# A change to a kernel

A Trainium2 kernel in Tile. Each change is traced through the code before it is run; then its result is given, and at the end why.

## The inputs

From the reference program:

~~~python
D_MODEL = 1024
BATCH = 1
SEQ = 512
DEPTH = 1
HEAD_DIM = 64
SSD_HEADS = 16
SSD_GROUPS = 2
SSD_STATE = 128
SSD_CONV = 4
SSD_CHUNK = 128
SSD_WIDTH = SSD_HEADS * HEAD_DIM
SSD_BC_WIDTH = SSD_GROUPS * SSD_STATE
SSD_XBC_WIDTH = SSD_WIDTH + 2 * SSD_BC_WIDTH
FOX_HEADS = 16
FOX_WIDTH = FOX_HEADS * HEAD_DIM
Q_BLOCK = 128
MIX_WIDTH = SSD_WIDTH + FOX_WIDTH
D_FF = 2816
FFN_CONV = 3
NORM_EPS = 1e-6
Z_END = SSD_WIDTH
XBC_END = Z_END + SSD_XBC_WIDTH
DT_END = XBC_END + SSD_HEADS
Q_END = DT_END + FOX_WIDTH
K_END = Q_END + FOX_WIDTH
V_END = K_END + FOX_WIDTH
IN_COLS = V_END + FOX_HEADS
PLE_DIM = 256
EPS = 1e-6
RET_HEADS = 4
RET_DK = 128
RET_DV = 128
RET_CHUNK = 128
SWA_HEADS = 8
SWA_KV_HEADS = 2
SWA_GROUP = SWA_HEADS // SWA_KV_HEADS
SWA_HD = 64
WINDOW = 128
N_GROUPS = 4
EXPERTS_PER_GROUP = 8
N_EXPERTS = N_GROUPS * EXPERTS_PER_GROUP
EXPERT_FF = 256
TOP_K = 2
RET_QK = RET_HEADS * RET_DK
RET_V = RET_HEADS * RET_DV
SWA_Q = SWA_HEADS * SWA_HD
def setup_inputs(seed=0):
    out = dict(first_inputs(seed))
    for name, value in second_inputs(seed + 1).items():
        if name != "x":
            out[name + "_2"] = value
    return out
def setup_inputs(seed=0):
    import zlib
    import numpy as np
    out = dict(_drawn_inputs(seed))
    spreads = {}
    factors = {'fox_q_norm_w': 6.348,
     'fox_k_norm_w': 5.681,
     'ffn_conv_b': 2.714,
     'mix_norm_g_2': 3.065,
     'ret_gn_g_2': 5.331,
     'ret_gn_b_2': 5.211,
     'q_norm_g_2': 8.0,
     'k_norm_g_2': 6.74,
     'attn_sinks_2': 115.165,
     'ffn_norm_g_2': 2.806,
     'b_router_group_2': 18.085,
     'b_router_expert_2': 6.475,
     'ple_gate_norm_g_2': 38.424,
     'ple_norm_g_2': 125.081}
    for name, (base, spread) in spreads.items():
        noise = np.random.default_rng([zlib.crc32(name.encode()), seed]).standard_normal(out[name].shape)
        drawn = base * np.exp(spread * noise) if base else spread * noise
        out[name] = jnp.asarray(drawn.astype(out[name].dtype))
    for name, factor in factors.items():
        out[name] = (out[name] * factor).astype(out[name].dtype)
    return out
~~~

## The kernel

This version passes the check below. Parts that the changes do not touch are left out, as marked.

~~~python
import math
from contextlib import ExitStack, contextmanager, nullcontext
import numpy as np
import concourse.bass as bass
import concourse.tile as tile
from concourse import mybir
F32 = mybir.dt.float32
F32R = mybir.dt.float32r
BF16 = mybir.dt.bfloat16
I32 = mybir.dt.int32
AF = mybir.ActivationFunctionType
OP = mybir.AluOpType
AX = mybir.AxisListType
PSUM = bass.MemoryType.PSUM
DRAM = bass.MemoryType.DRAM
T = 512
NT = 4
D = 1024
KB = 8
EPS = 1e-6
# ... lines 21 to 23 left out
DFF = 2816
FF_TILES = 22
FF_HALF = 11
RQ0, RK0, RV0, RG0, SQ0, SK0, SV0, GR0, GS0 = 0, 512, 1024, 1536, 2048, 2560, 2688, 2816, 3840
N_EXP = 32
SLOTS = 64
RING = (2, 3)
# ... lines 31 to 37 stand in the diff
    k, f = w.shape
    return np.ascontiguousarray(w.reshape(k // 128, 128, f // 128, 128).transpose(2, 1, 0, 3).reshape(f // 128, 128, k))
def _tiles_b(w, n=256):
    k, f = w.shape
    return np.ascontiguousarray(w.reshape(k // 128, 128, f // n, n).transpose(2, 1, 0, 3).reshape(f // n, 128, k // 128 * n))
def _constants():
    c = {}
# ... lines 45 to 49 left out
    lg = np.log1p(-np.exp2(-5.0 - np.arange(4)))
    diff = i[None, :] - i[:, None]
    dm = np.where(diff[None] >= 0, np.exp(np.maximum(diff, 0)[None] * lg[:, None, None]), 0.0) * 128 ** -0.5
    c["retmask"] = dm.transpose(1, 0, 2).reshape(128, 512)
    c["retzeta"] = (np.exp((127 - i)[:, None] * lg[None]) * 128 ** -0.5)
    c["retxi"] = np.tile(np.exp((i + 1)[None, :] * lg[:, None]).reshape(1, 512), (128, 1))
# ... lines 56 to 61 left out
    c["eidx"] = np.tile(np.arange(32)[None, :], (128, 1))
# ... lines 63 to 75 left out
def _prepare(inp):
# ... lines 77 to 95 left out
    a["wout2"] = _tiles_b(g["w_out_2"][0])
    gap = np.zeros((D, 4), np.float32)
    a["wr"] = _tiles_b(np.concatenate([g["w_router_group_2"][0], gap, g["w_router_expert_2"][0]], axis=1), 40)[0]
# ... lines 99 to 117 left out
    rows = [
# ... lines 119 to 137 left out
class Chip:
    def __init__(self, tc, ctx, a, dbg=None):
        self.tc, self.nc, self.ctx, self.a = tc, tc.nc, ctx, a
        self.dbg = dbg or (lambda *_: None)
        self.n = 0
        self.const = ctx.enter_context(tc.tile_pool(name="const", bufs=1))
        self.base = ctx.enter_context(tc.tile_pool(name="ring", bufs=1))
        self.use_rings()
        self.engines = "sv"
        self.small = ctx.enter_context(tc.tile_pool(name="small", bufs=2))
        self.psum = ctx.enter_context(tc.tile_pool(name="psum", bufs=1, space=PSUM))
        self.dram = ctx.enter_context(tc.tile_pool(name="dram", bufs=1, space=DRAM))
    def name(self, s):
        self.n += 1
        return f"{s}_{self.n}"
    def acc(self):
        return self.psum.tile([128, 512], F32, name=self.name("acc"), tag="acc", bufs=4)
    def aux(self):
        return self.psum.tile([128, 512], F32, name=self.name("aux"), tag="aux", bufs=4)
    def sm(self, shape, dt=F32, tag=None, bufs=None, pool=None):
        return (pool or self.small).tile(shape, dt, name=self.name(tag), tag=tag, bufs=bufs)
    def split(self, hi, lo, src, engines="sv"):
        nc = self.nc
        if engines[0] == "s":
            nc.scalar.activation(hi, src, AF.Copy)
        else:
            nc.vector.tensor_copy(hi, src)
        (nc.vector if engines[1] == "v" else nc.gpsimd).tensor_tensor(lo, src, hi.bitcast(F32), op=OP.subtract)
    def weights(self, src, engines=None):
        cols = src.shape[-1]
        return self.split_weights(self.fetch(src), engines, cols)
    def fetch(self, src, queue=None):
        raw = self.raw()
        (queue or self.nc.sync).dma_start(raw[:, :src.shape[-1]], src)
        return raw
    def split_weights(self, raw, engines=None, cols=1024):
# ... lines 174 to 176 left out
    def split_tiles(self):
        ring, n = next(self.pairs)
        return tuple(ring.tile([128, 1024], F32R, name=self.name("w" + k), tag="w" + k, bufs=n) for k in "hl")
    def raw(self):
        ring, n = next(self.raws)
        return ring.tile([128, 1024], F32, name=self.name("wr"), tag="wr", bufs=n)
# ... lines 183 to 186 left out
        p = p or self.tc.alloc_tile_pool(name=self.name("ring"), bufs=1)
        self.use_rings(*beside, (p, nr, n))
        return p
    def less_ring(self, p, beside=()):
        self.use_rings(*beside)
        p.release()
    def mm3(self, out, a, b, start, stop):
        mm = self.nc.tensor.matmul
        mm(out, a[0], b[0], start=start, stop=False)
        mm(out, a[0], b[1], start=False, stop=False)
        mm(out, a[1], b[0], start=False, stop=stop)
    def proj_a(self, xt, src, eat):
        k = src.shape[-1] // 128
        ps = self.acc()
        w = self.weights(src)
        for kb in range(k):
# ... lines 203 to 205 left out
    def proj_halves(self, xt, srcs, eat):
        ws = [self.weights(src) for src in srcs]
        ps = [self.acc() for _ in srcs]
# ... lines 209 to 217 left out
    def proj_b(self, xt, src, eat, n=256):
        k = src.shape[-1] // n
        per = 1024 // n
        ws = []
        for k0 in range(0, k, per):
            ws.append(self.weights(src[:, k0 * n:min(k, k0 + per) * n]))
        self.proj_b_loaded(xt, lambda kb: (ws[kb // per], (kb % per) * n), k, eat, n)
    def proj_bt(self, xt, srcs, eat, n=256, raws=()):
# ... lines 226 to 228 left out
        ws = [[self.split_weights(raws.pop(0), "sg") if raws else self.weights(src[:, k0 * n:min(k, k0 + per) * n])
               for k0 in range(0, k, per)] for src in srcs]
        for tp in range(NT // 2):
            ps = [self.acc().rearrange("p (a b) -> p a b", a=2) for _ in srcs]
            for ti in range(2):
                t = 2 * tp + ti
                xb = _block(xt, t)
                for i in range(len(srcs)):
                    for kb in range(k):
                        w, o = ws[i][kb // per], (kb % per) * n
                        self.mm3(ps[i][:, ti], (xb[0][:, kb], xb[1][:, kb]),
                                 (w[0][:, o:o + n], w[1][:, o:o + n]), kb == 0, kb == k - 1)
                    eat(t, i, ps[i][:, ti])
    def proj_b_loaded(self, xt, wsel, k, eat, n=256):
        for tp in range(NT // 2):
            ps = self.acc().rearrange("p (a b) -> p a b", a=2)
            for ti in range(2):
                t = slice((2 * tp + ti) * 128, (2 * tp + ti) * 128 + 128)
                for kb in range(k):
                    w, o = wsel(kb)
# ... lines 249 to 259 stand in the diff
        v.tensor_scalar(y.bitcast(I32), t.bitcast(I32), -1.0, float(0x5F3759DF), op0=OP.mult, op1=OP.add)
        for k in (1.0, -2.0, 16.0):
            if sh == [128, 1]:
                v.scalar_tensor_tensor(t, y, y, ms, op0=OP.mult, op1=OP.mult)
            else:
                v.tensor_tensor(t, y, y, op=OP.mult)
                v.tensor_tensor(t, t, ms, op=OP.mult)
            v.scalar_tensor_tensor(y, t, -3.0 * k * k, y, op0=OP.add, op1=OP.mult)
        v.tensor_scalar(y, y, -1.0 / 8192, None, op0=OP.mult)
        return y
    def row(self, key, pool, tag="row", t=None):
        o, n = ROWS_OFF[key]
        if t is None:
            t = pool.tile([128, n], F32, name=self.name(key), tag=tag, bufs=1)
        self.nc.sync.dma_start(t, self.a["rows"][:, o:o + n].to_broadcast([128, n]))
        return t
    def transpose(self, out, src, rows=128):
        self.nc.tensor.transpose(out, src, self.ident[:rows, :rows])
    def normalize(self, xt_, wrow, out, scratch, n=D):
        nc = self.nc
        ss = self.sm([128, 1], tag="nss")
        nc.scalar.activation(scratch, xt_, AF.Square, accum_out=ss)
# ... lines 282 to 300 left out
    def columns(self):
# ... lines 302 to 304 left out
        self.rows = self.const.tile([128, 108], F32, name="rows")
# ... lines 306 to 313 left out
    return [pool.tile([128, k, T], F32R, name=c.name(tag + s), tag=tag + s, bufs=1) for s in "hl"]
def first_mixer(c, xt, zraws):
    tc, nc, a = c.tc, c.nc, c.a
    v, s, pe = nc.vector, nc.scalar, nc.tensor
    xpool = c.tc.alloc_tile_pool(name="x", bufs=1, side="right")
# ... lines 319 to 329 left out
    ps = c.acc()
    for kb in range(KB):
# ... lines 332 to 335 left out
    ps = c.aux()
# ... lines 337 to 345 left out
    s.activation(u, u, AF.Exp, scale=-1.0)
# ... lines 347 to 364 left out
    ps = c.aux()
# ... lines 366 to 370 left out
        ps = c.aux()
# ... lines 372 to 381 left out
    with tc.tile_pool(name="ssd", bufs=1) as p:
# ... lines 383 to 459 left out
                xd = p.tile([128, 8, 64], F32, name=c.name("xd"), tag="xd", bufs=2)
# ... lines 461 to 484 left out
    c.engines = "sv"
    with tc.tile_pool(name="fox", bufs=1) as p:
# ... lines 487 to 584 left out
    c.engines = "sv"
# ... lines 586 to 588 left out
def add_product(c, x, xt, src, done=None):
    for n in range(2):
        c.proj_b(xt, src(n), residual(c, x, n))
    def eat(t, i, ps):
        o = x[t][:, 512 + i * 256:768 + i * 256]
        c.nc.vector.tensor_tensor(o, ps, o, op=OP.add)
        if i and done:
            done(t)
    c.proj_bt(xt, [src(2), src(3)], eat)
def residual(c, x, n):
    def eat(tp, ps):
        for ti in range(2):
            o = x[2 * tp + ti][:, n * 256:n * 256 + 256]
            c.nc.vector.tensor_tensor(o, ps[:, ti], o, op=OP.add)
    return eat
def resplit(c, xt, src, kbs):
    for kb in kbs:
        c.split(xt[0][:, kb, :], xt[1][:, kb, :], src[:, kb, :])
class Norm:
    def __init__(self, c, x, xt, w, work, tag="xn", bufs=3):
        self.c, self.x, self.xt, self.w = c, x, xt, w
        self.scratch = lambda: c.sm([128, D], tag=tag, bufs=bufs, pool=work)
    def block(self, t):
        xn = self.scratch()
        self.c.normalize(self.x[t], self.w, xn, xn)
        self.c.to_xt(xn, _block(self.xt, t))
def ffn(c, x, xt, follow):
    tc, nc, a = c.tc, c.nc, c.a
    v, s = nc.vector, nc.scalar
    extra = c.more_ring(*EXTRA)
    ring = (extra, *EXTRA)
    more = c.more_ring(0, FFN_SPLIT, beside=[ring])
    with tc.tile_pool(name="ffn", bufs=1) as p:
# ... lines 622 to 652 left out
def second_mixer(c, x, xt, xtp, xpool, extra):
    tc, nc, a = c.tc, c.nc, c.a
    v, s, pe = nc.vector, nc.scalar, nc.tensor
    p0 = tc.alloc_tile_pool(name="mix2", bufs=1)
    xd = c.dram.tile([NT, 128, D], F32, name="xd")
# ... lines 658 to 667 left out
    with tc.tile_pool(name="ret", bufs=1) as p:
# ... lines 669 to 744 left out
    p1 = tc.alloc_tile_pool(name="mix2b", bufs=1)
# ... lines 746 to 748 left out
    with tc.tile_pool(name="swa", bufs=1) as p:
# ... lines 750 to 770 left out
        for src, ss, n, tg in ((kk, kss, 8, "kr"), (q, qss, 32, "qr2")):
# ... lines 772 to 779 left out
        pk = c.aux()
# ... lines 781 to 803 left out
        def values(t, g, pb, nb):
# ... lines 805 to 814 left out
            tmp = p.tile([64, 4, 128], F32, name=c.name("sot"), tag="sot", bufs=1)
# ... lines 816 to 820 left out
        for t in range(NT):
# ... lines 822 to 824 left out
            for g in range(2):
                pb = p.tile([128, 4, 256], F32, name=c.name("spb"), tag="spb", bufs=2)
                nm = c.sm([128, 4], tag="snm")
                den = c.sm([128, 4], tag="sden")
                es = c.sm([128, 4], tag="ses")
                nss = []
                for hh in range(4):
# ... lines 832 to 836 left out
                    v.tensor_tensor_reduce(ns[:, :nk], sc[:, :nk], sbias[:, h * 256 + 256 - nk:h * 256 + 256],
                                           scale=-1.0, scalar=nsink[:, h:h + 1], op0=OP.add, op1=OP.min,
                                           accum_out=nm[:, hh:hh + 1])
                    s.activation(pb[:, hh, :nk], ns[:, :nk], AF.Exp, scale=-1.0, bias=nm[:, hh:hh + 1],
                                 accum_out=den[:, hh:hh + 1])
# ... lines 842 to 858 left out
    with tc.tile_pool(name="merge", bufs=1) as p:
# ... lines 860 to 863 left out
        xr2, xs2 = ([p.tile([128, 4, T], F32R, name=n + k) for k in "hl"] for n in ("xr2", "xs2"))
# ... lines 865 to 875 left out
        for i in range(KB // 2):
            w = c.weights(a["w_swa_o_2"][i])
            for j in range(2):
# ... lines 879 to 881 left out
                ps = c.acc()
                for kb in range(4):
                    o = slice(j * 512 + kb * 128, j * 512 + kb * 128 + 128)
                    c.mm3(ps, (w[0][:, o], w[1][:, o]), (xs2[0][:, kb, :], xs2[1][:, kb, :]), kb == 0, kb == 3)
                v.tensor_tensor(gs[f], gs[f], ps, op=OP.mult)
                v.tensor_tensor(gsum[:, f], gsum[:, f], gs[f], op=OP.add)
        xt = _xt_tiles(c, xtp, "xt")
        resplit(c, xt, gsum, range(KB))
    gp.release()
    p1.release()
    p0.release()
    c.less_ring(extra)
    xpool = tc.alloc_tile_pool(name="x2", bufs=1, side="right")
    x = residual_tiles(c, xpool)
# ... lines 896 to 902 stand in the diff
        self.c, self.rings, self.n = c, [], 0
    def add(self, pool, tag, n):
        self.rings += [(pool, tag, n)] * n
    def tile(self, dt=F32):
        pool, tag, n = self.rings[self.n % len(self.rings)]
        self.n += 1
        return pool.tile([128, 1024], dt, name=self.c.name("wc"), tag=tag, bufs=n)
    def fetch(self, src, queue=None):
        w = self.tile()
# ... lines 912 to 923 stand in the diff
        c, p, r = self.c, self.p, 64 * self.n
        ps = c.acc()
        for kb in range(KB):
            for i in range(self.n):
                c.nc.tensor.matmul(ps[self.half(i)], xg(kb, i), self.wu[kb // 2][i][:, kb % 2 * 512:kb % 2 * 512 + 512],
                                   start=kb == 0, stop=kb == KB - 1)
        self.hid = p.tile([r, 256], F32, name=c.name("hid"), tag="hid", bufs=2)
        c.nc.scalar.activation(self.hid, ps[:r, 0:256], AF.Silu)
        c.nc.vector.tensor_tensor(self.hid, self.hid, ps[:r, 256:512], op=OP.mult)
    def turn(self):
        c, p, r = self.c, self.p, 64 * self.n
        pt = c.aux()
        for j in range(2):
            c.transpose(pt[:, j * r:j * r + r], self.hid[:, j * 128:j * 128 + 128], r)
        self.hT = p.tile([128, 2, r], F32, name=c.name("hT"), tag="hT", bufs=2)
        c.nc.vector.tensor_copy(self.hT, pt[:, :2 * r].rearrange("p (j n) -> p j n", j=2))
    def down(self):
        c, r = self.c, 64 * self.n
        ps = [c.acc() for _ in range(2)]
        for j in range(2):
            for n in range(2):
                for i in range(self.n):
                    c.nc.tensor.matmul(ps[n][self.half(i)], self.hT[:, j, self.half(i)],
                                       self.wd[j][i][:, n * 512:n * 512 + 512], start=j == 0, stop=j == 1)
        c.nc.scalar.activation(self.rows[:, :512], ps[0][:r], AF.Copy)
        c.nc.vector.tensor_copy(self.rows[:, 512:], ps[1][:r])
        return self.rows
def overflow(c, x, routing, slot, wt, extra, pled, out):
# ... lines 952 to 956 left out
    some = nc.values_load(extra[0:1, 1:2], min_val=0, max_val=1, skip_runtime_bounds_check_because="0 or 1")
    wgu, wdn = a["wgu"].rearrange("e p c -> (e p) c"), a["wdn"].rearrange("e p c -> (e p) c")
    with tc.For_i(0, some, 1):
        ring = c.more_ring(2, 5)
# ... lines 961 to 963 left out
        hf = [_hf_tile(c, routing.p, t) for t in range(NT)]
        w = c.row("n_ffn2", p)
        for t in range(NT):
            xi = c.sm([128, D], tag="x3", bufs=1, pool=p)
            nc.sync.dma_start(xi, routing.xd[t])
            xn = c.sm([128, D], tag="x3n", bufs=1, pool=p)
# ... lines 970 to 972 left out
        xt = BlockTiles(c, routing.p)
        ple = p.tile([128, NT, D], F32, name="ople")
        r = []
        for t in range(NT):
            nc.sync.dma_start(ple[:, t], pled[t])
            xn = c.sm([128, D], tag="x3n", bufs=1, pool=p)
            ss = c.sm([128, 1], tag="nss")
# ... lines 980 to 992 left out
def more_rounds(c, p, ring, x, hf, rel, wt, iota, wgu, wdn, rounds):
    tc, nc = c.tc, c.nc
    v, s, pe = nc.vector, nc.scalar, nc.tensor
    chunks = Chunks(c)
    chunks.add(ring, "wr", 2)
    chunks.add(ring, "wh", 5)
    with tc.For_i(0, rounds * N_EXP * SLOTS, N_EXP * SLOTS) as r:
        with tc.For_i(0, N_EXP, 1) as e:
            ohe = p.tile([128, NT, SLOTS], F32R, name="ohe")
            ohw = p.tile([SLOTS, NT, 128], F32, name="ohw")
            for t in range(NT):
                o = p.tile([128, 2, SLOTS], F32, name="ohe0")
                for k in range(2):
                    v.tensor_scalar(o[:, k], iota[:, :SLOTS], rel[:, k, t:t + 1], None, op0=OP.is_equal)
                v.tensor_tensor(ohe[:, t], o[:, 0], o[:, 1], op=OP.add)
                for k in range(2):
                    v.tensor_scalar(o[:, k], o[:, k], wt[:, k, t:t + 1], None, op0=OP.mult)
                v.tensor_tensor(o[:, 0], o[:, 0], o[:, 1], op=OP.add)
                ps = c.aux()
                c.transpose(ps[:SLOTS, :128], o[:, 0])
                s.copy(ohw[:, t], ps[:SLOTS, :128])
            v.tensor_scalar(rel, rel, float(SLOTS), None, op0=OP.subtract)
            xg = p.tile([128, KB, SLOTS], F32, name="xge")
            for kb in range(KB):
                ps = c.aux()
                for t in range(NT):
                    for k in range(2):
                        pe.matmul(ps[:, :SLOTS], hf[t][:, k, kb * 128:kb * 128 + 128], ohe[:, t],
# ... lines 1021 to 1027 stand in the diff
            for t in range(NT):
                for n in range(2):
                    ps = c.acc()
                    ns = slice(n * 512, n * 512 + 512)
                    pe.matmul(ps, ohw[:, t], y[:, ns], start=True, stop=True)
                    v.tensor_tensor(x[t][:, ns], x[t][:, ns], ps, op=OP.add)
def _hf_tile(c, p, t):
    return p.tile([128, 2, D], F32R, name=c.name("hf"), tag=f"hf{t}", bufs=1)
class BlockTiles:
    def __init__(self, c, p):
        self.make = lambda t: _hf_tile(c, p, t).rearrange("p x (k n) -> p x k n", k=KB)
        self.tiles = {}
# ... lines 1040 to 1043 left out
class Routing:
    def __init__(self, c, x):
        tc, nc, a = c.tc, c.nc, c.a
        v = nc.vector
        self.c, self.x = c, x
        self.p = p = tc.alloc_tile_pool(name="moe", bufs=1, side="right")
        self.ring = tc.alloc_tile_pool(name="ring2", bufs=1, side="right")
        self.rp = rp = tc.alloc_tile_pool(name="route", bufs=1, side="right")
        o0 = CONST_OFF["iota64"][0]
        self.cst = p.tile([128, 288], F32, name="cst3")
        nc.sync.dma_start(self.cst, a["const"][:, o0:o0 + 288])
        self.hf = [_hf_tile(c, p, t) for t in range(NT)]
        self.wr = rp.tile([128, KB, 40], F32, name="wr")
        nc.sync.dma_start(self.wr, a["wr"].rearrange("p (k e) -> p k e", k=KB))
        v.tensor_tensor(self.wr, self.wr, c.col("n_ffn2", 0, KB)[:, :, None].to_broadcast([128, KB, 40]), op=OP.mult)
        self.rb = rp.tile([128, 40], F32, name="rb40")
        v.memset(self.rb[:, 4:8], NEG)
# ... lines 1061 to 1067 stand in the diff
        self.onesb = p.tile([128, 128], BF16, name="onesb")
        v.memset(self.onesb, 1.0)
        self.m = [self.sm([NT, 5], f"m{k}") for k in range(2)]
        self.o = [self.sm([NT, 5, 8], f"o{k}") for k in range(2)]
        self.oh = self.sm([2, NT, 4, 8], "oh")
        self.both = self.sm([NT, 32], "rboth", BF16)
# ... lines 1074 to 1118 stand in the diff
            v.tensor_reduce(m, vals, axis=AX.X, op=OP.max)
            v.tensor_tensor(o, vals, m[:, :, :, None].to_broadcast([128, n, 5, 8]), op=OP.is_ge)
            i = sm([5, 8], "ti")
            flat = lambda x: x.rearrange("p t g e -> p (t g) e")
            v.scalar_tensor_tensor(flat(i), eidx[:, None, :8].to_broadcast([128, 5 * n, 8]), 64.0, flat(o),
                                   op0=OP.subtract, op1=OP.mult)
            im = sm([5], "tm")
            v.tensor_reduce(im, i, axis=AX.X, op=OP.min)
            v.tensor_tensor(o, i, im[:, :, :, None].to_broadcast([128, n, 5, 8]), op=OP.is_equal)
            return o
        o = [top(0, self.lg[:, tt])]
        rest = sm([5, 8], "rest")
        v.scalar_tensor_tensor(rest, o[0], -3e38, self.lg[:, tt], op0=OP.mult, op1=OP.add)
        o.append(top(1, rest))
        group = o[0][:, :, 0, 0:4, None].to_broadcast([128, n, 4, 8])
        for k in range(2):
# ... lines 1135 to 1156 stand in the diff
    p, rp, hf, slot, both = routing.p, routing.rp, routing.hf, routing.slot, routing.both
    iota = routing.cst[:, :256]
    xtp.release()
    op = tc.alloc_tile_pool(name="onehot", bufs=1)
    def onehot_tile():
        return op.tile([128, NT, 256], F32R, name=c.name("ohq"), tag="ohq", bufs=1)
    def onehot(oq, t, s4):
        o = op.tile([128, 256], F32, name=c.name("oht"), tag="oht", bufs=1)
        v.tensor_scalar(o, iota, s4[:, 0, t:t + 1], None, op0=OP.is_equal)
        return v.scalar_tensor_tensor(oq[:, t], iota, s4[:, 1, t:t + 1], o, op0=OP.is_equal, op1=OP.add)
    def gather(ps, oq, kbs, ts, whole=()):
        for j, kb in enumerate(kbs):
            ks = slice(kb * 128, kb * 128 + 128)
            for t in ts:
                start, stop = t == 0 and j == 0, t == NT - 1 and j == 1
                if t in whole:
                    pe.matmul(ps[:, j], routing.xn[t][:, ks], oq[:, t].bitcast(F32), start=start, stop=stop)
                    continue
                for k in range(2):
                    pe.matmul(ps[:, j], hf[t][:, k, ks], oq[:, t], start=start and k == 0, stop=stop and k == 1)
    def part(ps):
        return ps.rearrange("p (j n) -> p j n", j=2)
    oq = onehot_tile()
    parts = []
    for t in range(NT):
        onehot(oq, t, slot)
    whole = range(SPLIT, NT)
    for t in range(NT):
        for kb in range(0, KB, 2):
# ... lines 1186 to 1236 stand in the diff
    for k, n in zip("rhl", (RING[0], RING[1], RING[1])):
        chunks.add(c.base, "w" + k, n)
    def slots4(q):
# ... lines 1240 to 1263 stand in the diff
        for t in range(NT):
            o = [p.tile([128, 128], F32, name=c.name("ohw"), tag=tag, bufs=1) for tag in ("ohw", "ohw2")]
            for k in range(2):
                v.tensor_scalar(o[k], iota[:, 128:], s4[:, k, t:t + 1], wt[:, k, t:t + 1], op0=OP.is_equal, op1=OP.mult)
            v.tensor_tensor(o[0], o[0], o[1], op=OP.add)
            ps = c.aux()
            c.transpose(ps[:, :128], o[0])
            v.tensor_scalar(oT[:, t * 128:t * 128 + 128], ps[:, :128], 0.0, None, op0=OP.is_gt)
            v.tensor_reduce(sums[:, t:t + 1], ps[:, :128], axis=AX.X, op=OP.add)
        v.tensor_reduce(w, sums, axis=AX.X, op=OP.add)
    def tail():
        y = last.rows
        xt = BlockTiles(c, moe)
        junk = op.tile([128, D], F32, name="junk", tag="ohq", bufs=1)
        raws, w, pairs, r = [], [], {}, {}
        def fetch(i):
            raws.append(chunks.fetch(a["wpleg"][i // 4][:, i % 4 * 1024:i % 4 * 1024 + 1024], nc.sync if i < 4 else nc.scalar))
        def split(i):
            w.append(gate_weights(c, raws[i], i, [chunks.tile(F32R) for _ in "hl"]))
# ... lines 1283 to 1300 left out
        def end(t):
            for n, ps in enumerate(pairs[t]):
                ns = slice(n * 512, n * 512 + 512)
                v.tensor_tensor(x[t][:, ns], x[t][:, ns], ps, op=OP.add)
        def turn(t):
            c.to_xt(x[t], xt(t))
        def squares(ts):
            ss = c.sm([128, len(ts)], tag="gss")
            for i, t in enumerate(ts):
                s.activation(junk, x[t], AF.Square, accum_out=ss[:, i:i + 1])
            rs = c.rsqrt(ss, 1.0 / D, "gr")
            r.update({t: rs[:, i:i + 1] for i, t in enumerate(ts)})
        def logits(t, n, between=lambda: None):
            ps = c.aux() if n else c.acc()
            gate(c, ps, xt(t), w[4 * n:4 * n + 4], between)
# ... lines 1316 to 1323 stand in the diff
        last.turn()
        split(0)
        last.down()
        for n in range(2):
            half(n)
        pair(0)
        gathered(0, 0, False)
        split(1)
# ... lines 1332 to 1334 left out
        split(2)
        gathered(2, 0, True)
        pair(1)
        turn(0)
        split(3)
# ... lines 1340 to 1347 left out
        ps = {0: logits(0, 0, lambda: turn(1))}
# ... lines 1349 to 1351 left out
        ps[1] = logits(1, 0, lambda: turn(2))
        pair(3)
        end(3)
        split(5)
        ps[2] = logits(2, 0, lambda: turn(3))
        split(6)
        split(7)
# ... lines 1359 to 1362 left out
        ps[3] = logits(3, 0)
        for t in range(2, NT):
            eat(ps[t], t, 0)
        for t in range(NT - 1):
            eat(logits(t, 1), t, 512)
        for o in (0, 256):
# ... lines 1369 to 1383 stand in the diff
            if e == 28:
                late, yh, yl = (chunks.tile(F32R) for _ in range(3))
                ws = p.tile([128, 1], F32, name="wslot")
                turned(late[:, :T], ws)
            if e < COMBINED:
                last.turn()
                if q < 7:
                    dispatch(*nxt, 2 * e4 + 2)
                nc.scalar.dma_start(ydram[e * SLOTS:(e + 2) * SLOTS], last.down())
            if e4 == 2:
                cur = nxt
            if e + 2 == COMBINED:
                yg = [_hf_tile(c, moe, t).bitcast(F32) for t in range(NT)]
                for t in range(NT):
                    for k in range(2):
                        nc.gpsimd.indirect_dma_start(out=yg[t][:, k], out_offset=None, in_=ydram[:, :],
# ... lines 1400 to 1408 stand in the diff
def ple_values(c, p):
    nc, a = c.nc, c.a
    v, s = nc.vector, nc.scalar
    pled = c.dram.tile([NT, 128, D], F32, name="pled")
    w = c.row("n_ple", p)
    hi, lo = (w.rearrange("p (k t) -> p k t", k=2) for w in c.weights(a["pT"]))
    ws = [c.weights(a["wple"][kb]) for kb in range(2)]
    for t in range(NT):
        tb = slice(t * 128, t * 128 + 128)
        o = p.tile([128, D], F32, name=c.name("ple"), tag="ple", bufs=2)
        sq = c.sm([128, 2], tag="pss")
        ss = c.sm([128, 1], tag="pss1")
        for n in range(2):
            ns = slice(n * 512, n * 512 + 512)
            ps = c.acc()
            for kb in range(2):
                c.mm3(ps, (hi[:, kb, tb], lo[:, kb, tb]), (ws[kb][0][:, ns], ws[kb][1][:, ns]), kb == 0, kb == 1)
            s.activation(o[:, ns], ps, AF.Copy)
            s.activation(ps, ps, AF.Square, accum_out=sq[:, n:n + 1])
        v.tensor_reduce(ss, sq, axis=AX.X, op=OP.add)
        r = c.rsqrt(ss, 1.0 / D, "pr")
        nc.gpsimd.tensor_tensor(o, o, w, op=OP.mult)
        s.activation(o, o, AF.Copy, scale=r)
        nc.gpsimd.dma_start(pled[t], o)
    return pled
def gate_weights(c, raw, i, hl=None):
# ... lines 1435 to 1440 left out
def gate(c, ps, xb, w, between=lambda: None, o=0, n=512):
    for kb in range(KB):
# ... lines 1443 to 1446 left out
def gated(c, g, ps, r, x, ple, out, eng=None):
    nc = c.nc
    nc.scalar.activation(g, ps, AF.Sigmoid, scale=r)
# ... lines 1450 to 1452 left out
def emit(tc, a, out, dbg=None, stop=None):
    with ExitStack() as ctx:
# ... lines 1455 to 1457 left out
        x0 = tc.alloc_tile_pool(name="x0", bufs=1, side="right")
# ... lines 1459 to 1467 left out
        xtp = tc.alloc_tile_pool(name="xt", bufs=1)
        xt = _xt_tiles(c, xtp, "xt")
        for t in range(NT):
            xn = c.sm([128, D], tag="xn", bufs=2, pool=x0)
# ... lines 1472 to 1475 left out
        xt = _xt_tiles(c, xtp, "xt")
# ... lines 1477 to 1484 left out
        work = tc.alloc_tile_pool(name="norm", bufs=1, side="right")
        extra = c.more_ring(*EXTRA)
        xf = tc.alloc_tile_pool(name="xf", bufs=1)
        xt = _xt_tiles(c, xf, "xf")
        resplit(c, xt, mixf, range(KB))
        norm = Norm(c, x, _xt_tiles(c, xtp, "xt"), c.row("n_ffn", work), work)
# ... lines 1491 to 1496 left out
        xt, extra = ffn(c, x, norm.xt, lambda: Norm(c, x, _xt_tiles(c, xtp, "xt"), c.row("n_mix2", work), work))
# ... lines 1498 to 1500 left out
        xpool, x, routing, pled = second_mixer(c, x, xt, xtp, xpool, extra)
# ... lines 1502 to 1517 left out
~~~

## The check

Each version is built for the chip and then run in the instruction-level simulator with its race detector on. The run must end, and the outputs must be finite and agree with the reference within bounds. A version can fail by a data race, a semaphore race, a deadlock, NaN or inf, wrong values, a read of memory that it has not written, or a refusal by the build. The simulator fills memory that was never written with NaN and refuses most reads of bytes that still belong to an earlier tile. Tile gives a tile its slot at its first write; tiles of one tag take their slots in the order in which the code first writes them, while other ready work may be reordered; a deadlock over slots is found when the kernel is built.

## Change 1, to the kernel above

~~~diff
--- before.py
+++ after.py
@@ -31,7 +31,8 @@
 EXTRA = (2, 2)
 FFN_SPLIT = 1
 RING2 = 15
-RING3 = 5
+RING3 = 3
+RING4 = 2
 SPLIT = 2
 COMBINED = 30
 def _tiles_a(w):
@@ -249,11 +250,16 @@
                     self.mm3(ps[:, ti, :n], (xt[0][:, kb, t], xt[1][:, kb, t]),
                              (w[0][:, o:o + n], w[1][:, o:o + n]), kb == 0, kb == k - 1)
             eat(tp, ps)
-    def rsqrt(self, ss, scale, tag="rs", pool=None):
+    def rsqrt(self, ss, scale, tag="rs", pool=None, more=None):
         v = self.nc.vector
         sh = list(ss.shape)
         ms = self.sm(sh, F32, tag + "m", pool=pool)
-        v.tensor_scalar(ms, ss, scale, EPS, op0=OP.mult, op1=OP.add)
+        if more is None:
+            v.tensor_scalar(ms, ss, scale, EPS, op0=OP.mult, op1=OP.add)
+        else:
+            m0 = self.sm(sh, F32, tag + "0", pool=pool)
+            v.tensor_scalar(m0, more, scale, EPS, op0=OP.mult, op1=OP.add)
+            v.scalar_tensor_tensor(ms, ss, scale, m0, op0=OP.mult, op1=OP.add)
         y = self.sm(sh, F32, tag + "y", pool=pool)
         t = self.sm(sh, F32, tag + "t", pool=pool)
         v.tensor_scalar(t.bitcast(I32), ms.bitcast(I32), 1, None, op0=OP.logical_shift_right)
@@ -896,7 +902,9 @@
     for t in range(NT):
         nc.sync.dma_start(x[t], xd[t])
     routing = Routing(c, x)
-    add_product(c, x, xt, lambda n: a["wout2"][n], routing.block)
+    for n in range(2):
+        c.proj_b(xt, a["wout2"][n], residual(c, x, n))
+    routing.last(xt, [a["wout2"][n] for n in (2, 3)])
     return xpool, x, routing, pled
 class Chunks:
     def __init__(self, c):
@@ -912,12 +920,12 @@
         (queue or self.c.nc.sync).dma_start(w, src)
         return w
 class Pair:
-    def __init__(self, c, p, chunks, wgu, wdn):
+    def __init__(self, c, p, rows, chunks, wgu, wdn):
         self.c, self.p, self.n = c, p, len(wgu)
         fetch = lambda ws, i: [chunks.fetch(w[:, i * 1024:i * 1024 + 1024]) for w in ws]
         self.wu = [fetch(wgu, i) for i in range(4)]
         self.wd = [fetch(wdn, i) for i in range(2)]
-        self.rows = p.tile([64 * self.n, D], F32, name=c.name("ye"), tag="ye", bufs=2)
+        self.rows = rows.tile([64 * self.n, D], F32, name=c.name("ye"), tag="ye", bufs=2)
     def half(self, i):
         return slice(64 * i, 64 * i + 64)
     def up(self, xg):
@@ -1021,7 +1029,7 @@
                                   start=t == 0 and k == 0, stop=t == NT - 1 and k == 1)
                 s.copy(xg[:, kb], ps[:, :SLOTS])
             rows = bass.ds(e * 128, 128)
-            ex = Pair(c, p, chunks, [wgu[rows]], [wdn[rows]])
+            ex = Pair(c, p, p, chunks, [wgu[rows]], [wdn[rows]])
             ex.up(lambda kb, i: xg[:, kb])
             ex.turn()
             y = ex.down()
@@ -1061,7 +1069,7 @@
         v.tensor_copy(self.rb[:, 0:4], c.srow("rb")[:, 0:4])
         v.tensor_copy(self.rb[:, 8:], c.srow("rb")[:, 4:])
         self.lg = self.sm([NT, 5, 8], "lg")
-        self.pl, self.rs, self.xn, self.ss = {}, {}, {}, self.sm([NT], "rss")
+        self.pl, self.rs, self.xn, self.ee, self.ss = {}, {}, {}, {}, self.sm([2, NT], "rss")
         self.xd = c.dram.tile([NT, 128, D], F32, name="x3d")
         self.strib = p.tile([128, 128], BF16, name="strib")
         v.tensor_tensor(self.strib, c.tri, c.ident, op=OP.subtract)
@@ -1074,45 +1082,89 @@
         self.slot = c.small.tile([128, 2, NT], F32, name="slot", bufs=1)
     def sm(self, shape, tag, dt=F32):
         return self.rp.tile([128] + shape, dt, name=self.c.name(tag), tag=tag)
-    def block(self, t):
-        c, x, rp = self.c, self.x[t], self.rp
-        nc, s = c.nc, c.nc.scalar
-        hT = rp.tile([128, KB, 128], F32, name=c.name("hT"), tag="hT", bufs=2)
-        s.activation(self.hf[t][:, 0], x, AF.Square, accum_out=self.ss[:, t:t + 1])
-        for q in range(0, KB, 4):
+    def last(self, xt, srcs):
+        c, x = self.c, self.x
+        pe, v, s = c.nc.tensor, c.nc.vector, c.nc.scalar
+        ws = [[c.weights(src[:, k * 1024:k * 1024 + 1024]) for k in range(2)] for src in srcs]
+        hT, acc = {}, {}
+        def turn(t, q):
+            if t not in hT:
+                hT[t] = self.rp.tile([128, KB, 128], F32, name=c.name("hT"), tag="hT", bufs=2)
             ps = c.aux()
             for j in range(4):
-                c.transpose(ps[:, j * 128:j * 128 + 128], x[:, (q + j) * 128:(q + j + 1) * 128])
-            (c.nc.vector.tensor_copy if t == NT - 1 and q else s.copy)(hT[:, q:q + 4], ps.rearrange("p (j t) -> p j t", j=4))
-        self.pl[t] = c.aux()[:, :40]
-        for kb in range(KB):
-            nc.tensor.matmul(self.pl[t], hT[:, kb], self.wr[:, kb], start=kb == 0, stop=kb == KB - 1)
-        if t:
-            self.route(range(2) if t == 1 else range(t, t + 1))
-        s.dma_start(self.xd[t], x)
-    def route(self, ts):
-        c, v, s = self.c, self.c.nc.vector, self.c.nc.scalar
-        tt = slice(ts[0], ts[-1] + 1)
-        rs = c.rsqrt(self.ss[:, tt], 1.0 / D, f"rr{ts[0]}", self.rp)
-        for i, t in enumerate(ts):
-            v.scalar_tensor_tensor(self.lg[:, t].rearrange("p g e -> p (g e)"), self.pl[t], rs[:, i:i + 1], self.rb,
-                                   op0=OP.mult, op1=OP.add)
+                c.transpose(ps[:, j * 128:j * 128 + 128], x[t][:, (q + j) * 128:(q + j + 1) * 128])
+            s.copy(hT[t][:, q:q + 4], ps.rearrange("p (j t) -> p j t", j=4))
+        def square(t, h):
+            s.activation(self.hf[t][:, h, :512], x[t][:, h * 512:h * 512 + 512], AF.Square, accum_out=self.ss[:, h, t:t + 1])
+        def logits(t, kbs=range(KB)):
+            if kbs[0] == 0:
+                self.pl[t] = c.aux()[:, :40]
+            for kb in kbs:
+                pe.matmul(self.pl[t], hT[t][:, kb], self.wr[:, kb], start=kb == 0, stop=kb == KB - 1)
+        def product(t, i, kbs=range(KB)):
+            if t % 2 == 0 and kbs[0] == 0:
+                acc[i] = c.acc().rearrange("p (a b) -> p a b", a=2)
+            for kb in kbs:
+                w, o = ws[i][kb // 4], kb % 4 * 256
+                c.mm3(acc[i][:, t % 2], tuple(h[:, kb, t * 128:t * 128 + 128] for h in xt),
+                      (w[0][:, o:o + 256], w[1][:, o:o + 256]), kb == 0, kb == KB - 1)
+            if kbs[-1] == KB - 1:
+                o = x[t][:, 512 + i * 256:768 + i * 256]
+                self.added = v.tensor_tensor(o, acc[i][:, t % 2], o, op=OP.add)
+        first, rest = range(4), range(4, KB)
+        with self.c.tc.manual_schedule(engines={mybir.EngineType.PE, mybir.EngineType.Activation}):
+            product(0, 0)
+            turn(0, 0)
+            square(0, 0)
+            product(0, 1)
+            turn(1, 0)
+            square(1, 0)
+            product(1, 0)
+            turn(0, 4)
+            square(0, 1)
+            product(1, 1)
+            logits(0)
+            turn(2, 0)
+            square(2, 0)
+            product(2, 0)
+            turn(1, 4)
+            square(1, 1)
+            product(2, 1, first)
+            logits(1)
+            self.choose((0, 1))
+            turn(3, 0)
+            square(3, 0)
+            product(2, 1, rest)
+            self.scale(0)
+            self.scale(1)
+            product(3, 0)
+            turn(2, 4)
+            square(2, 1)
+            product(3, 1, first)
+            logits(2)
+            self.choose((2,))
+            self.scale(2)
+            logits(3, first)
+            product(3, 1, rest)
+            self.rank((0, 1))
+            square(3, 1)
+            turn(3, 4)
+            logits(3, rest)
+            self.choose((3,))
+            self.scale(3)
+            self.rank((2,))
+            self.rank((3,))
+        for t in range(NT):
+            s.dma_start(self.xd[t], x[t])
+    def choose(self, ts):
+        c, v = self.c, self.c.nc.vector
+        n, tt = len(ts), slice(ts[0], ts[-1] + 1)
+        rs = c.rsqrt(self.ss[:, 1, tt], 1.0 / D, f"rr{ts[0]}", self.rp, self.ss[:, 0, tt])
         for i, t in enumerate(ts):
             self.rs[t] = rs[:, i:i + 1]
-            if t < SPLIT:
-                self.halve(t)
-            else:
-                self.xn[t] = self.rp.tile([128, D], F32, name=c.name("xn"), tag="xn", bufs=NT - SPLIT)
-                s.activation(self.xn[t], self.x[t], AF.Copy, scale=self.rs[t])
-        self.slots(ts)
-    def halve(self, t):
-        x, h, rs = self.x[t], self.hf[t], self.rs[t]
-        self.c.nc.scalar.activation(h[:, 0], x, AF.Copy, scale=rs)
-        self.c.nc.vector.scalar_tensor_tensor(h[:, 1], x, rs, h[:, 0].bitcast(F32), op0=OP.mult, op1=OP.subtract)
-    def slots(self, ts):
-        c, n, tt = self.c, len(ts), slice(ts[0], ts[-1] + 1)
+            v.scalar_tensor_tensor(self.lg[:, t].rearrange("p g e -> p (g e)"), self.pl[t], self.rs[t], self.rb,
+                                   op0=OP.mult, op1=OP.add)
         sm, oh = lambda shape, tag, dt=F32: self.sm([n] + shape, f"{tag}{n}", dt), self.oh[:, :, tt]
-        v, pe = c.nc.vector, c.nc.tensor
         eidx = self.cst[:, 256:288]
         def top(k, vals):
             m, o = self.m[k][:, tt], self.o[k][:, tt]
@@ -1135,22 +1187,36 @@
             v.tensor_tensor(oh[:, k], group, o[k][:, :, 1:], op=OP.mult)
         oh = oh.rearrange("p k t g e -> p k t (g e)")
         v.tensor_tensor(self.both[:, tt], oh[:, 0], oh[:, 1], op=OP.add)
+        tmp, self.ee[ts[0]] = self.sm([2, n, 32], f"rtmp0{n}"), self.sm([2, n], f"ree{ts[0]}")
+        v.tensor_tensor(tmp, oh, eidx[:, None, None, :].to_broadcast([128, 2, n, 32]), op=OP.mult)
+        v.tensor_reduce(self.ee[ts[0]], tmp, axis=AX.X, op=OP.add)
+    def rank(self, ts):
+        c, n, tt = self.c, len(ts), slice(ts[0], ts[-1] + 1)
+        v, pe = c.nc.vector, c.nc.tensor
         ps = c.aux()[:, :n * 32].rearrange("p (t e) -> p t e", t=n)
         for i, t in enumerate(ts):
             for t2 in range(t):
                 pe.matmul(ps[:, i], self.onesb, self.both[:, t2], start=t2 == 0, stop=False)
             pe.matmul(ps[:, i], self.strib, self.both[:, t], start=t == 0, stop=True)
-        tmp = [self.sm([2, n, 32], f"rtmp{k}{n}") for k in range(2)]
-        ee, rk, ri = (self.sm([2, n], f"{k}{n}", dt) for k, dt in (("ree", F32), ("rrk", F32), ("rri", I32)))
-        v.tensor_tensor(tmp[0], oh, eidx[:, None, None, :].to_broadcast([128, 2, n, 32]), op=OP.mult)
-        v.tensor_reduce(ee, tmp[0], axis=AX.X, op=OP.add)
-        v.tensor_tensor(tmp[1], ps[:, None].to_broadcast([128, 2, n, 32]), oh, op=OP.mult)
-        v.tensor_reduce(rk, tmp[1], axis=AX.X, op=OP.add)
+        tmp, oh = self.sm([2, n, 32], f"rtmp1{n}"), self.oh[:, :, tt].rearrange("p k t g e -> p k t (g e)")
+        rk, ri = (self.sm([2, n], f"{k}{n}", dt) for k, dt in (("rrk", F32), ("rri", I32)))
+        v.tensor_tensor(tmp, ps[:, None].to_broadcast([128, 2, n, 32]), oh, op=OP.mult)
+        v.tensor_reduce(rk, tmp, axis=AX.X, op=OP.add)
         v.tensor_copy(ri, rk)
         slot = self.slot[:, :, tt]
-        v.scalar_tensor_tensor(slot, ee, float(SLOTS), rk, op0=OP.mult, op1=OP.add)
+        v.scalar_tensor_tensor(slot, self.ee[ts[0]], float(SLOTS), rk, op0=OP.mult, op1=OP.add)
         v.tensor_scalar(ri, ri, 6, None, op0=OP.logical_shift_right)
         v.scalar_tensor_tensor(slot, ri, float((N_EXP - 1) * SLOTS), slot, op0=OP.mult, op1=OP.add)
+    def scale(self, t):
+        if t < SPLIT:
+            self.halve(t)
+        else:
+            self.xn[t] = self.rp.tile([128, D], F32, name=self.c.name("xn"), tag="xn", bufs=NT - SPLIT)
+            self.c.nc.scalar.activation(self.xn[t], self.x[t], AF.Copy, scale=self.rs[t])
+    def halve(self, t):
+        x, h, rs = self.x[t], self.hf[t], self.rs[t]
+        self.c.nc.scalar.activation(h[:, 0], x, AF.Copy, scale=rs)
+        self.c.nc.vector.scalar_tensor_tensor(h[:, 1], x, rs, h[:, 0].bitcast(F32), op0=OP.mult, op1=OP.subtract)
 def experts(c, x, routing, xtp, pled, out):
     tc, nc, a = c.tc, c.nc, c.a
     v, s, pe = nc.vector, nc.scalar, nc.tensor
@@ -1186,51 +1252,8 @@
             if t == 0:
                 parts.append(part(c.acc()))
             gather(parts[kb // 2], oq, (kb, kb + 1), (t,), whole)
-    for t in whole:
-        routing.halve(t)
-    sm, (m1, m2) = routing.sm, routing.m
-    pr5 = sm([NT, 5, 8], "pr5")
-    v.tensor_tensor(pr5, routing.lg, m1[:, :, :, None].to_broadcast([128, NT, 5, 8]), op=OP.subtract)
-    s.activation(pr5, pr5, AF.Exp)
-    p1, p2 = sm([NT, 5], "p1"), sm([NT, 5], "p2")
-    v.tensor_reduce(p1, pr5, axis=AX.X, op=OP.add)
-    v.reciprocal(p1, p1)
-    v.tensor_tensor(p2, m2, m1, op=OP.subtract)
-    s.activation(p2, p2, AF.Exp)
-    v.tensor_tensor(p2, p2, p1, op=OP.mult)
-    sel, pk = sm([2, NT, 4], "sel"), sm([2, NT], "pk")
-    for k, m in enumerate((p1, p2)):
-        v.tensor_tensor(sel[:, k], m[:, :, 1:], routing.o[0][:, :, 0, 0:4], op=OP.mult)
-    v.tensor_reduce(pk, sel, axis=AX.X, op=OP.add)
-    den = sm([NT], "rden")
-    v.tensor_tensor(den, pk[:, 0], pk[:, 1], op=OP.add)
-    v.reciprocal(den, den)
-    v.tensor_tensor(den, den, p1[:, :, 0], op=OP.mult)
-    wt = c.small.tile([128, 2, NT], F32, name="wt", bufs=1)
-    sloti = c.small.tile([128, 2, NT], I32, name="sloti", bufs=1)
-    v.tensor_tensor(wt, pk, den[:, None, :].to_broadcast([128, 2, NT]), op=OP.mult)
-    pc = c.aux()
-    for t in range(NT):
-        pe.matmul(pc[:, :32], routing.onesb, both[:, t], start=t == 0, stop=t == NT - 1)
-    cmax = sm([1], "rcmax")
-    v.tensor_reduce(cmax, pc[:, :32], axis=AX.X, op=OP.max)
-    v.tensor_scalar(cmax, cmax, float(SLOTS - 1), None, op0=OP.add)
-    extra = p.tile([128, 2], I32, name="extra")
-    v.tensor_copy(extra[:, 0:1], cmax)
-    v.tensor_scalar(extra[:, 0:1], extra[:, 0:1], 6, None, op0=OP.logical_shift_right)
-    v.tensor_scalar(extra[:, 0:1], extra[:, 0:1], -1, None, op0=OP.add)
-    v.tensor_scalar(extra[:, 1:2], extra[:, 0:1], 1, None, op0=OP.min)
-    rp.release()
-    c.dbg("slot", slot)
-    c.dbg("wt", wt)
-    rows = COMBINED * SLOTS
-    ydram = c.dram.tile([rows, D], F32, name="ydram")
-    first = c.small.tile([128, 2, NT], F32, name="first", bufs=1)
-    v.tensor_scalar(first, slot, float(rows), None, op0=OP.is_lt)
-    v.tensor_tensor(first, first, wt, op=OP.mult)
-    v.tensor_scalar(sloti, slot, float(rows - 1), None, op0=OP.min)
     ring3 = tc.alloc_tile_pool(name="ring3", bufs=1)
-    moe, p = p, tc.alloc_tile_pool(name="exp", bufs=1)
+    moe, p0 = p, tc.alloc_tile_pool(name="exp0", bufs=1)
     chunks = Chunks(c)
     chunks.add(routing.ring, "wc", RING2)
     chunks.add(ring3, "wc", RING3)
@@ -1240,24 +1263,25 @@
         s4 = c.sm([128, 2, NT], tag="s4")
         v.tensor_scalar(s4, slot, float(256 * q), None, op0=OP.subtract)
         return s4
-    def xg_tile():
-        return p.tile([128, KB, 4, 64], F32, name=c.name("xg"), tag="xg", bufs=2)
+    def xg_tile(q):
+        return (p if q % 2 else p0).tile([128, KB, 4, 64], F32, name=c.name("xg"), tag="xg", bufs=1)
     def onehots(q):
         s4 = slots4(q)
         oq = onehot_tile()
         for t in range(NT):
             onehot(oq, t, s4)
-        return oq, xg_tile()
+        return oq, q
     def dispatch(oq, xg, kb, ps=None):
         if ps is None:
             ps = part(c.aux())
             gather(ps, oq, (kb, kb + 1), range(NT))
         for j in range(2):
             xk, pk, g = xg[:, kb + j], ps[:, j].rearrange("p (e n) -> p e n", e=4), c.col("n_ffn2", kb + j)
-            if j:
+            if kb % 4:
                 s.activation(xk, pk, AF.Copy, scale=g)
             else:
-                v.tensor_scalar(xk, pk, g, None, op0=OP.mult)
+                r = v.tensor_scalar(xk, pk, g, None, op0=OP.mult)
+        return r if kb % 4 == 0 else None
     def turned(oT, w):
         s4 = slots4(7)
         sums = p.tile([128, NT], F32, name="wsum")
@@ -1316,8 +1340,8 @@
             return ps
         def eat(ps, t, o, n=512, eng=None):
             ns = slice(o, o + n)
-            tag = "ye" if t % 2 else "xg"
-            g = p.tile([128, n], F32, name=c.name("g"), tag=tag, bufs=2)
+            pool, tag, bufs = (p, "ye", 2) if t % 2 else (p if t else p0, "xg", 1)
+            g = pool.tile([128, n], F32, name=c.name("g"), tag=tag, bufs=bufs)
             gated(c, g, ps, r[t], x[t][:, ns], ple[t][:, ns], out[t * 128:t * 128 + 128, ns], eng)
         for i in range(4):
             fetch(i)
@@ -1369,15 +1393,65 @@
             pl = c.acc()[:, :256]
             gate(c, pl, xt(NT - 1), w[4:], o=o, n=256)
             eat(pl, NT - 1, 512 + o, 256, v)
-    cur = oq, xg_tile()
+    cur, taken = (oq, xg_tile(0)), None
     for kb in range(0, KB, 2):
-        dispatch(*cur, kb, parts[kb // 2])
+        taken = dispatch(*cur, kb, parts[kb // 2]) or taken
+    later = ExitStack()
+    later.enter_context(tc.issue_after(taken.ins))
+    for t in whole:
+        routing.halve(t)
+    sm, (m1, m2) = routing.sm, routing.m
+    pr5 = sm([NT, 5, 8], "pr5")
+    v.tensor_tensor(pr5, routing.lg, m1[:, :, :, None].to_broadcast([128, NT, 5, 8]), op=OP.subtract)
+    s.activation(pr5, pr5, AF.Exp)
+    p1, p2 = sm([NT, 5], "p1"), sm([NT, 5], "p2")
+    v.tensor_reduce(p1, pr5, axis=AX.X, op=OP.add)
+    v.reciprocal(p1, p1)
+    v.tensor_tensor(p2, m2, m1, op=OP.subtract)
+    s.activation(p2, p2, AF.Exp)
+    v.tensor_tensor(p2, p2, p1, op=OP.mult)
+    sel, pk = sm([2, NT, 4], "sel"), sm([2, NT], "pk")
+    for k, m in enumerate((p1, p2)):
+        v.tensor_tensor(sel[:, k], m[:, :, 1:], routing.o[0][:, :, 0, 0:4], op=OP.mult)
+    v.tensor_reduce(pk, sel, axis=AX.X, op=OP.add)
+    den = sm([NT], "rden")
+    v.tensor_tensor(den, pk[:, 0], pk[:, 1], op=OP.add)
+    v.reciprocal(den, den)
+    v.tensor_tensor(den, den, p1[:, :, 0], op=OP.mult)
+    wt = c.small.tile([128, 2, NT], F32, name="wt", bufs=1)
+    sloti = c.small.tile([128, 2, NT], I32, name="sloti", bufs=1)
+    v.tensor_tensor(wt, pk, den[:, None, :].to_broadcast([128, 2, NT]), op=OP.mult)
+    pc = c.aux()
+    for t in range(NT):
+        pe.matmul(pc[:, :32], routing.onesb, both[:, t], start=t == 0, stop=t == NT - 1)
+    cmax = sm([1], "rcmax")
+    v.tensor_reduce(cmax, pc[:, :32], axis=AX.X, op=OP.max)
+    v.tensor_scalar(cmax, cmax, float(SLOTS - 1), None, op0=OP.add)
+    extra = p.tile([128, 2], I32, name="extra")
+    v.tensor_copy(extra[:, 0:1], cmax)
+    v.tensor_scalar(extra[:, 0:1], extra[:, 0:1], 6, None, op0=OP.logical_shift_right)
+    v.tensor_scalar(extra[:, 0:1], extra[:, 0:1], -1, None, op0=OP.add)
+    v.tensor_scalar(extra[:, 1:2], extra[:, 0:1], 1, None, op0=OP.min)
+    c.dbg("slot", slot)
+    c.dbg("wt", wt)
+    rows = COMBINED * SLOTS
+    ydram = c.dram.tile([rows, D], F32, name="ydram")
+    first = c.small.tile([128, 2, NT], F32, name="first", bufs=1)
+    v.tensor_scalar(first, slot, float(rows), None, op0=OP.is_lt)
+    v.tensor_tensor(first, first, wt, op=OP.mult)
+    v.tensor_scalar(sloti, slot, float(rows - 1), None, op0=OP.min)
+    nxt = onehots(1)
+    later.close()
+    rp.release()
+    p = tc.alloc_tile_pool(name="exp", bufs=1)
+    ring4 = tc.alloc_tile_pool(name="ring4", bufs=1)
+    chunks.add(ring4, "wc", RING4)
     with tc.manual_schedule(engines={mybir.EngineType.PE}):
         for e in range(0, N_EXP, 2):
             q, e4 = divmod(e, 4)
             if e4 == 0 and q < 7:
-                nxt = onehots(q + 1)
-            last = Pair(c, p, chunks, [a["wgu"][e + i] for i in range(2)], [a["wdn"][e + i] for i in range(2)])
+                nxt = (nxt if q == 0 else onehots(q + 1))[0], xg_tile(q + 1)
+            last = Pair(c, p0, p, chunks, [a["wgu"][e + i] for i in range(2)], [a["wdn"][e + i] for i in range(2)])
             last.up(lambda kb, i: cur[1][:, kb, e4 + i])
             if q < 7:
                 dispatch(*nxt, 2 * e4)
@@ -1400,9 +1474,8 @@
                                                      in_offset=bass.IndirectOffsetOnAxis(ap=sloti[:, k, t:t + 1], axis=0))
     with tc.manual_schedule(engines={mybir.EngineType.PE, mybir.EngineType.Activation, mybir.EngineType.DVE, mybir.EngineType.Pool}):
         tail()
-    p.release()
-    ring3.release()
-    op.release()
+    for pool in (ring4, p, p0, ring3, op):
+        pool.release()
     routing.ring.release()
     overflow(c, x, routing, slot, wt, extra, pled, out)
     moe.release()
~~~

### Trace

1. The hunks in order.
   - Constants: `RING3` goes 5 to 3, and `RING4 = 2` is new.
   - `rsqrt` gains `more`, with a new tile under `tag + "0"`.
   - `second_mixer` replaces `add_product(..., routing.block)` with two `proj_b` calls and `routing.last`.
   - `Pair` takes its `ye` tile from a separate pool, and `more_rounds` passes `p` twice.
   - `ss` becomes [128, 2, NT], and `ee` is new.
   - `block`, `route` and `slots` become `last`, `choose`, `rank` and `scale`, with PE and Activation under `manual_schedule`. Tags touched include `acc`, `aux`, `hT`, `wh`, `wl`, `ree*`, `rtmp*`.
   - `experts` delays the weight computation behind `tc.issue_after`, splits the pool into `exp0` and `exp`, and gives `xg` one buffer in each.
   - The releases at the end become a loop over five pools.

2. `rsqrt` with `more`. The two lines give m0 = more*scale + EPS and ms = ss*scale + m0, the same sum over both halves. For `choose((0, 1))` the shape is [128, 2], and for single blocks [128, 1]. The tags rr00, rr20 and rr30 differ from rr0m, rr0y and rr0t. This closes.

3. Do the squares run before the second half of x is final? `square(0, 1)` stands after both `product(0, 0)` and `product(0, 1)`. `square(2, 1)` and `turn(2, 4)` stand after `product(2, 1, rest)`, and `square(3, 1)` after `product(3, 1, rest)`. The add at `kbs[-1] == KB - 1` is traced first each time, so the tile dependency is recorded. The junk written to `hf[t][:, h, :512]` is overwritten in full by `halve`, before gather for t < 2 and later for t = 2, 3.

4. Accumulation groups in PSUM. `acc[i]` holds t = 0 and t = 1 in two halves of one bank. The Trainium skill's PSUM page says a `first_mm` clears the bits of the whole bank, but the t = 0 half has finished before t = 1 starts, in PE order. `product(2, 1, first)` stays open across `logits(1)` and the transposes, which write aux banks; no other start touches its bank before `rest`. `logits(3, first)` likewise owns its aux bank.

5. The `aux` tag, four slots. The order is turn(0,0), turn(1,0), turn(0,4), pl0, turn(2,0), turn(1,4), pl1, turn(3,0), turn(2,4), pl2, pl3, rank(0,1), turn(3,4), rank(2), rank(3). Turns are freed by ACT copies already ahead in ACT order. pl0 and pl1 are freed by `choose((0, 1))`, which needs only pl1 and finished squares. At rank(0,1) the long-lived tiles are pl2 and pl3. No cycle appears here. `hT` has two slots: hT[2] is first written after `logits(0)`, and hT[3] after `logits(1)`, so both are free in time.

6. The weight pairs in `last`. `ws = [[c.weights(src[:, k * 1024:k * 1024 + 1024]) for k in range(2)] for src in srcs]` makes four pairs: ws00, ws01, ws10, ws11. How many slots are there? `second_mixer` runs `c.less_ring(extra)` beforehand, which calls `self.use_rings(*beside)` with an empty `beside`, the same call as in `__init__`. The base ring is described by `RING = (2, 3)`. The line `zip("rhl", (RING[0], RING[1], RING[1]))` confirms two `wr`, three `wh` and three `wl` in `c.base`. `split_tiles` uses `bufs=n`, so n = 3. `Routing` allocates `ring2`, but only `Chunks` uses it, under `wc`. The body of `use_rings` is left out; no printed call adds another ring here.

7. Four pairs over three slots, run by hand. The two `proj_b` calls take two pairs each and release them after their last matmul. Then ws00, ws01 and ws10 take the three slots. ws11 can be first written only when ws00 is released. `kb // 4` picks the pair, so ws00 is read by `product(t, 0)` for kb 0 to 3 at every t from 0 to 3. Its last reader is in `product(3, 0)`.

8. Where does ws11 get its first reader on PE? `product(0, 1)` at kb = 4 reads ws[1][1]. It is the second product in the block, behind only `product(0, 0)`, `turn(0, 0)` and their neighbours. `product(1, 0)`, `product(2, 0)` and `product(3, 0)` come later. The block stands under `manual_schedule(engines={PE, Activation})`, so PE keeps the written order. Thus PE stands at `product(0, 1)`, kb = 4, waiting for ws11; ws11 waits for ws00's slot; that slot waits for `product(3, 0)`, which PE cannot reach. That is a cycle.

9. How did the former version get by with the same four pairs? `proj_bt` also built four pairs and looped t, i, kb, but PE was not under a manual order there. With ws11 missing, `t=0, i=1` could stop after kb 3 while the ready i = 0 work of t = 1, 2 and 3 went ahead: it reads only ws00 and ws01. The first writes of `acc` still fall in code order, because the second bank is first written with ws10, which is present; the third bank is also free among four. Then ws00 is released and ws11 enters. The manual order removes exactly this freedom, so the disagreement of four against three is resolved and the suspicion stands.

10. Could ws01 or ws10 be released sooner and serve instead? ws01 is read by `product(3, 0)` too, and ws10 by `product(3, 1, first)`. Both lie behind `product(0, 1)` in PE order. No slot frees.

11. The `experts` side. `dispatch` returns `r` for kb 0 and 4, so `taken` is an instruction. `onehots(1)` reuses `ohq` after the round 0 gathers. `xg_tile(q)` alternates `p0` and `p`, so round q + 1 reuses the buffer of round q - 1, whose readers come earlier in PE order. `rp.release()` precedes the allocation of `exp`, and its readers `sm(...)` are traced before it. The release order ring4, p, p0, ring3, op reverses the allocation. `chunks.add(ring4, ...)` comes before the first fetch. Nothing fails there on its own.

12. Weighing. Steps 6 to 10 give a slot cycle that no schedule avoids as long as the base ring holds three pairs, and it is met while building, before any value is computed. The forecast is a deadlock over the `wh` and `wl` slots in `last`; the remaining doubt is the unseen body of `use_rings`.

Verdict before the run: it deadlocks (chance of passing: 14 in 100).

### Result

The version deadlocked.

~~~text
DeadlockException: Deadlock detected!
Tile wh_1856_12345 (needed by I-12347, InstActivation from kernel.py::163) is waiting for a slot of tag 'wh' of pool 'ring' (bufs=3); all of that tag's slots are held by wh_1847_12327, wh_1850_12333, wh_1853_12339.
Tile wc_1978_13093 (needed by I-13094, InstDMACopy from kernel.py::920) is waiting for a slot of tag 'wr' of pool 'ring' (bufs=2); all of that tag's slots are held by wc_1977_13091, wr_1855_12343.
Tile wc_2003_13204 (needed by I-13205, InstDMACopy from kernel.py::920) is waiting for a slot of tag 'wc' of pool 'ring2' (bufs=15); all of that tag's slots are held by wc_1950_12978, wc_1951_12980, wc_1952_12982, wc_1953_12984, wc_1954_12986, wc_1955_12988, wc_1956_12990, wc_1957_12992, wc_1958_12994, wc_1959_12996, wc_1960_12998, wc_1961_13000, wc_1971_13079, wc_1972_13081, wc_1973_13083.
If the tiles on a line above must be live at the same time, raise bufs= for their tag or give some of them another tag.
  line 1587, in kernel: with tile.TileContext(nc) as tc:
~~~

## Trying a fix

Step 8 found this fault: `wh_1856_12345` is the high half of ws11, and the three holders are the pairs ws00, ws01 and ws10. The `wr` and `wc` lines queue behind it. The fourth pair needs slots of its own; `ring2`, still unused there, has them.

~~~diff
--- before.py
+++ after.py
@@ -1086,5 +1086,8 @@
         c, x = self.c, self.x
         pe, v, s = c.nc.tensor, c.nc.vector, c.nc.scalar
-        ws = [[c.weights(src[:, k * 1024:k * 1024 + 1024]) for k in range(2)] for src in srcs]
+        ws = [[c.weights(src[:, k * 1024:k * 1024 + 1024]) for k in range(2 - i)] for i, src in enumerate(srcs)]
+        spare = [self.ring.tile([128, 1024], F32R, name=c.name("w" + k), tag="wc", bufs=RING2) for k in "hl"]
+        c.split(*spare, c.fetch(srcs[1][:, 1024:2048]))
+        ws[1].append(spare)
         hT, acc = {}, {}
         def turn(t, q):
~~~

Three pairs fit the base ring, and ws11 takes two of the fifteen `wc` slots before any expert chunk, so `product(0, 1)` can run. Shape, tag and `bufs` match those of `Chunks`, so no space is added. The last two of the first fifteen chunks of `ring2` wait for `product(3, 1, rest)`, which needs no chunk. What remains is a second fault hidden by the deadlock, in the `experts` order. Chance of passing: 77 in 100.

The patched version passed the check.

The run confirms that the build no longer deadlocks and that the values agree with the reference; the patched version was not run on a chip. The patch cures the fault and keeps the written order in `last`. It gives up early fetching into two `ring2` slots until `product(3, 1, rest)` has read ws11. Reordering the products so that three pairs suffice is another place to mend, at the cost of part of the interleaving; it was not run.

## Why change 1 failed

The deciding rule is that a tile, when all slots of its tag are held, waits for one until the last accesses, write or read, of a tile holding one have run. The build's message states the wait, and the written order of PE comes from `manual_schedule`. Before the change `proj_bt` had no such order on PE, so other ready work, likely the `i = 0` products of later blocks, could run first and free a pair.

On a chip. The build stops while the instructions are being ordered, so no program exists and nothing reaches a chip.

The trace in hindsight. The forecast was right, and steps 6 to 10 decided it. Step 6's slot count rested on the left-out `use_rings`, and the message settles that doubt. Step 9's account of how the old order escaped is inference about the scheduler, though the passing kernel does show four pairs without a manual order in `proj_bt`.

Step 5's "No cycle appears here" covers `aux` alone, and the passing run bears it out.

To carry over. When a manual order is put on an engine, count for each tag the tiles its instructions need live together, and check that for each tile that must wait, the last access of at least one tile whose slot it can take comes before its own first access, write or read, in that order.
